# A change to a kernel

A Trainium2 kernel in raw Bass. Each change is traced through the code before it is run; then its result is given, and at the end why.

## The inputs

From the reference program:

~~~python
D_MODEL = 1024
BATCH = 1
SEQ = 1024
DEPTH = 2
DEC_BATCH = 8
DEC_SEQ = 1
PAST_LEN = 1024
PAGE_SIZE = 128
N_MIXERS = 2
N_ATTN_LAYERS = (DEPTH + N_MIXERS - 1) // N_MIXERS
N_RET_LAYERS = DEPTH // N_MIXERS
ATTN_HEAD_DIM = 64
ATTN_HEADS = D_MODEL // ATTN_HEAD_DIM
ATTN_KV_HEADS = 4
WINDOW = 128
ROPE_THETA = 10000.0
RET_KEY_DIM = 256
RET_HEADS = D_MODEL // RET_KEY_DIM
RET_VALUE_DIM = 2 * RET_KEY_DIM
RET_CHUNK = 128
D_FF = 256 * ((8 * D_MODEL // 3 + 255) // 256)
CONV_WIDTH = 3
LN_EPS = 1e-5
GN_EPS = 1e-5
DEEPNORM_ALPHA = (2.0 * DEPTH) ** 0.25
DEEPNORM_BETA = (8.0 * DEPTH) ** -0.25
kernel_name = 'swa_sink_retention_convffn_step'
_drawn_inputs = setup_inputs
def setup_inputs(seed: int = 0) -> dict:
    key = jax.random.key(seed)
    ks = jax.random.split(key, 20)
    def nrm(k, shape, scale):
        return jax.random.normal(k, shape, jnp.float32) * scale
    qkv_dim = (ATTN_HEADS + 2 * ATTN_KV_HEADS) * ATTN_HEAD_DIM
    ret_in_dim = 2 * RET_HEADS * RET_KEY_DIM + 2 * RET_HEADS * RET_VALUE_DIM
    return {
        'x_prompt': nrm(ks[0], (BATCH, SEQ, D_MODEL), 1.0),
        'x_sample': nrm(ks[1], (DEC_BATCH, DEC_SEQ, D_MODEL), 1.0),
        'cache_k_win': nrm(ks[2], (N_ATTN_LAYERS, DEC_BATCH, WINDOW, ATTN_KV_HEADS, ATTN_HEAD_DIM), 1.0),
        'cache_v_win': nrm(ks[3], (N_ATTN_LAYERS, DEC_BATCH, WINDOW, ATTN_KV_HEADS, ATTN_HEAD_DIM), 1.0),
        'state_ret': nrm(ks[4], (N_RET_LAYERS, DEC_BATCH, RET_HEADS, RET_KEY_DIM, RET_VALUE_DIM), 0.1),
        'state_conv': nrm(ks[5], (DEPTH, DEC_BATCH, CONV_WIDTH - 1, D_FF), 1.0),
        'attn_w_qkv': nrm(ks[6], (N_ATTN_LAYERS, D_MODEL, qkv_dim), D_MODEL ** -0.5),
        'attn_sinks': nrm(ks[7], (N_ATTN_LAYERS, ATTN_HEADS), 0.5),
        'attn_w_o': nrm(ks[8], (N_ATTN_LAYERS, ATTN_HEADS * ATTN_HEAD_DIM, D_MODEL), DEEPNORM_BETA * (ATTN_HEADS * ATTN_HEAD_DIM) ** -0.5),
        'ret_w_in': nrm(ks[9], (N_RET_LAYERS, D_MODEL, ret_in_dim), D_MODEL ** -0.5),
        'ret_w_o': nrm(ks[10], (N_RET_LAYERS, RET_HEADS * RET_VALUE_DIM, D_MODEL), DEEPNORM_BETA * (RET_HEADS * RET_VALUE_DIM) ** -0.5),
        'ffn_w_in': nrm(ks[11], (DEPTH, D_MODEL, 2 * D_FF), D_MODEL ** -0.5),
        'ffn_conv_w': nrm(ks[12], (DEPTH, CONV_WIDTH, D_FF), CONV_WIDTH ** -0.5),
        'ffn_conv_b': nrm(ks[13], (DEPTH, D_FF), 0.02),
        'ffn_w_out': nrm(ks[14], (DEPTH, D_FF, D_MODEL), DEEPNORM_BETA * D_FF ** -0.5),
        'ln_mix_g': 1.0 + nrm(ks[15], (DEPTH, D_MODEL), 0.02),
        'ln_mix_b': nrm(ks[16], (DEPTH, D_MODEL), 0.02),
        'ln_ffn_g': 1.0 + nrm(ks[17], (DEPTH, D_MODEL), 0.02),
        'ln_ffn_b': nrm(ks[18], (DEPTH, D_MODEL), 0.02),
    }
def setup_inputs(seed=0):
    import zlib
    import numpy as np
    out = dict(_drawn_inputs(seed))
    spreads = {}
    factors = {'attn_sinks': 46.471, 'ffn_conv_b': 8.0}
    for name, (base, spread) in spreads.items():
        noise = np.random.default_rng([zlib.crc32(name.encode()), seed]).standard_normal(out[name].shape)
        drawn = base * np.exp(spread * noise) if base else spread * noise
        out[name] = __import__('jax').numpy.asarray(drawn.astype(out[name].dtype))
    for name, factor in factors.items():
        out[name] = (out[name] * factor).astype(out[name].dtype)
    return out
~~~

## The kernel

This version passes the check below. Parts that the changes do not touch are left out, as marked.

~~~python
import math
import numpy as np
import concourse.bass as bass
from concourse import mybir
from contextlib import ExitStack
F32 = mybir.dt.float32
F32R = mybir.dt.float32r
ALU = mybir.AluOpType
ACT = mybir.ActivationFunctionType
AXX = mybir.AxisListType.X
P = 128
D = 1024
# ... lines 13 to 15 left out
KT = D // P
NCH = 3
CH = TOK // NCH
HD = 64
NG = 4
GH = 4
W = 128
NB = SEQ // W
RH = 4
RK = 256
# ... lines 26 to 39 left out
NI = RH * NB
BATCH = 3
LN_0MIX, LN_0FFN, LN_1MIX, LN_1FFN = range(4)
def columns(c):
    return slice(c * CH, (c + 1) * CH)
# ... lines 45 to 152 left out
    bank, before, held = {}, {}, {}
# ... lines 154 to 173 left out
        bank[key] = b
        before[key] = held.get(b)
# ... lines 176 to 212 left out
RET_SEMS = ("m_in dec_in cq0 cq1 cv cg0 cg1 turned q_hi q_lo v_hi v_lo k_hi k_lo inner inn i_hi i_lo kv state out_ "
            "s_hi s_lo stats small root ga back ob ob_hi ob_lo oh_out ol_out st_in0 st_in1 st_out0 st_out1 decay outer "
            "x_in x_ing masks rows x_part x_sum xv xv_out vb x_o x_stats x_small x_root x_ga x_back xo xo_hi xo_lo xoh_out xol_out "
            "s_out oin0 oin1 oin2 oin3 oin4 oin5").split()
def after(eng, sem, value):
    if value > 0:
        eng.wait_ge(sem, value)
# ... lines 220 to 223 left out
def last_columns(half):
    part = slice(half * CH // 2, (half + 1) * CH // 2)
    return slice(2 * CH + part.start, 2 * CH + part.stop), part
def att_bank(g, q):
    if q < 8 or (g == NG - 1 and q < 16):
        return q % 2
    return (0, 1, 5)[q % 3] if g == NG - 1 else (0, 1, 3, 4)[q % 4]
# ... lines 231 to 236 stand in the diff
    pass
def build(nc, A):
    ctx = ExitStack()
    with ctx:
        K = Kit()
        K.A = A
# ... lines 243 to 249 stand in the diff
                size = 4 * math.prod(shape[1:])
                t = nc.alloc_sbuf_tensor_at(name, shape, dt, offset=here[0], align_bytes=32)
                here[0] += (size + 31) // 32 * 32
                assert here[0] <= TOP, (name, here[0])
                return t
            return sb
        sb = place(BASE)
        K.raw = sb("raw", [P, RAW, SLAB])
        K.wh = sb("wh", [P, 6, SLAB], F32R)
        K.wl = sb("wl", [P, 6, SLAB], F32R)
        K.xh = sb("xh", [P, KT, TOK], F32R)
        K.xl = sb("xl", [P, KT, TOK], F32R)
        K.y = sb("y", [P, KT, TOK])
        K.ident = sb("ident", [P, P])
        K.ones = sb("ones", [P, P])
        K.gbs = sb("gbs", [P, 4, 2, KT])
        K.eps = sb("eps", [P, 1])
        K.warm = sb("warm", [P, 1])
        K.taps = sb("taps", [P, FT * 4])
        K.past = sb("past", [P, FT, 2, NS])
        K.cout = sb("cout", [P, FT * 10])
        sb = place(REGION)
        K.ab = sb("f_ab", [P, 3, 2 + TOK])
        K.cv = sb("f_cv", [P, 3, CH])
        K.hh = sb("f_hh", [P, 2, 2, TOK], F32R)
        K.hl = sb("f_hl", [P, 2, 2, TOK], F32R)
        K.ms = sb("n_ms", [P, CH])
        K.sq = sb("n_sq", [P, KT, CH])
        sb = place(REGION)
        K.a_v = sb("a_v", [P, VR, HD])
        K.a_vf = sb("a_vf", [P, HD])
        K.a_vs = sb("a_vs", [NS, HD])
        K.a_qk = sb("a_qk", [P, 2, 384])
        K.a_prob = sb("a_prob", [P, 2, GH, 2 * W])
        K.a_st = sb("a_st", [P, 8, GH])
        K.a_pt = sb("a_pt", [P, 2, GH * W])
        K.a_oh = sb("a_oh", [P, 2, TOK], F32R)
        K.a_ol = sb("a_ol", [P, 2, TOK], F32R)
        K.a_sq = sb("a_sq", [HD, 5, NS])
        K.a_kc = sb("a_kc", [HD, NS, W])
        K.a_vc = sb("a_vc", [P, NS, HD])
        K.a_ss = sb("a_ss", [P, 32])
        K.a_new = sb("a_new", [32, NS + 1])
        K.a_of = sb("a_of", [P, 2, NS])
        K.a_sp = sb("a_sp", [32, W + 1])
        K.a_sst = sb("a_sst", [32, 8])
        K.a_spt = sb("a_spt", [P, 32])
        K.a_dg = sb("a_dg", [32, 32])
        K.a_pn = sb("a_pn", [NS, 32])
        K.mask = sb("mask", [P, 2 * W])
        K.sinkb = sb("sinkb", [P, NG * GH])
        K.sinkc = sb("sinkc", [32, NG])
        K.same = sb("same", [32, NS])
        sb("a_gap", [P, 1152])
        K.a_t1 = sb("a_t1", [P, 2, 320])
        K.a_t2 = sb("a_t2", [P, 2, 320])
        K.a_sm = sb("a_sm", [P, GH, 2 * W])
        K.a_qh = sb("a_qh", [P, 256], F32R)
        K.a_ql = sb("a_ql", [P, 256], F32R)
        K.a_kh = sb("a_kh", [P, KR * W], F32R)
        K.a_kl = sb("a_kl", [P, KR * W], F32R)
        K.cosT = sb("cosT", [P, NB + 1, 32])
        K.sinT = sb("sinT", [P, NB + 1, 32])
        sb = place(REGION)
        K.cosR = sb("cosR", [P, TOK])
        K.sinR = sb("sinR", [P, TOK])
        K.prod = sb("p_prod", [P, 4, CH])
        K.rot = sb("p_rot", [P, 2, 2, CH])
        K.plain = sb("p_plain", [P, 2, CH])
        K.obh = sb("r_obh", [P, 4, W], F32R)
        K.obl = sb("r_obl", [P, 4, W], F32R)
        K.ga = sb("r_ga", [P, RV])
        K.ob = K.ga[:, :].rearrange("p (a n) -> p a n", a=4)
        K.xv = sb("r_xv", [NS, RV])
        K.xu = sb("r_xu", [NS, RV])
        K.xo = sb("r_xo", [P, 4, NS])
        K.xoh = sb("r_xoh", [P, 4, NS], F32R)
        K.xol = sb("r_xol", [P, 4, NS], F32R)
        K.xs = sb("r_xs", [P, 2, NT, NS])
        K.st6 = sb("r_st6", [P, 6])
        K.st = sb("r_st", [P, 8])
        K.xst6 = sb("r_xst6", [NS, 6])
        K.xst = sb("r_xst", [NS, 8])
        K.dec = sb("r_dec", [P, 2, W + 5])
        K.state = sb("r_state", [P, 2, RV])
        K.s0 = sb("r_s0", [P, 2, 2, RV])
        K.vb = sb("r_vb", [P, RV])
        K.cxq = sb("r_cxq", [P, 2, 4, W])
        K.cxv = sb("r_cxv", [P, 4, W])
        K.cxg = sb("r_cxg", [P, 2, 4, W])
        K.kdh = sb("r_kdh", [P, RK], F32R)
        K.kdl = sb("r_kdl", [P, RK], F32R)
        K.inn = sb("r_inn", [P, W])
        K.ih = sb("r_ih", [P, W], F32R)
        K.il = sb("r_il", [P, W], F32R)
        K.qm = sb("r_qm", [P, 2, NS, NS])
        K.k16 = sb("r_k16", [P, 2, NS])
        K.m8 = sb("r_m8", [P, NS, NS])
# ... lines 348 to 358 stand in the diff
                sync_engine(sp, K)
            @block.tensor
            def _(pe):
                tensor_engine(pe, K)
            @block.scalar
            def _(act):
# ... lines 365 to 373 left out
def accumulate(pe, out, terms):
    n = len(terms)
    for k, (ah, al, bh, bl) in enumerate(terms):
        pe.matmul(out, ah, bh, start=(k == 0), stop=False)
        pe.matmul(out, ah, bl, start=False, stop=False)
        mm = pe.matmul(out, al, bh, start=False, stop=(k == n - 1))
    return mm
def tensor_engine(pe, K):
    S, T, R, bank = K.S, K.T, K.R, K.bank
    wh, wl, xh, xl, ident = K.wh, K.wl, K.xh, K.xl, K.ident
    def tile(s, k):
        kk = slice(k * P, (k + 1) * P)
# ... lines 386 to 390 left out
    def up_job(key, s, ch):
        free(key)
        c = columns(ch)
        accumulate(pe, bank[BANK[key]][:, 0:CH], [(*tile(s, k), xh[:, k, c], xl[:, k, c]) for k in range(KT)])\
            .then_inc(S["jobs"], 1)
    def up_half(key, s, ch, half):
# ... lines 397 to 399 left out
        for k in range(4 * half, 4 * half + 4):
# ... lines 401 to 403 left out
            mm = pe.matmul(out, al, xh[:, k, c], start=False, stop=(k == KT - 1))
        if half:
            mm.then_inc(S["jobs"], 1)
# ... lines 407 to 413 left out
    def var(u):
# ... lines 415 to 417 left out
        for k in range(2):
            mm = pe.matmul(b[:, 0:CH], K.ones[:, :], K.sq[:, k, :], start=(k == 0), stop=(k == 1))
        mm.then_inc(S["n_var"], 1)
# ... lines 421 to 428 left out
    def last_var(half):
        b, c = bank[LAST_BANK[half]], slice(half * CH // 2, (half + 1) * CH // 2)
        pe.wait_ge(S["n_sum2"], 12 + half)
        pe.wait_ge(S["n_inv"], 11)
        for k in range(2):
            mm = pe.matmul(b[:, c], K.ones[:, :], K.sq[:, k, c], start=(k == 0), stop=(k == 1))
        mm.then_inc(S["n_var"], 1)
    def attention(g):
# ... lines 437 to 441 left out
        def project(b):
# ... lines 443 to 452 left out
            t = slice(b * W, b * W + m)
            terms = []
            for k in range(KT):
                kk = slice(k * P, (k + 1) * P)
                terms.append((xh[:, k, t], xl[:, k, t], wh[:, 0:3, kk], wl[:, 0:3, kk]))
            accumulate(pe, o, terms).then_inc(S["jobs"], 1)
        def turn(b):
# ... lines 460 to 465 left out
            if b < NB:
                for j in range(3):
                    t = pe.transpose(bank[2][:, j * P:(j + 1) * P], K.a_qk[:, b % 2, j * P:(j + 1) * P], ident[:, :])
            else:
                for j in range(5):
                    t = pe.transpose(bank[2][0:HD, j * NS:(j + 1) * NS], K.a_qk[0:NS, b % 2, j * HD:(j + 1) * HD],
                                     ident[0:NS, 0:NS])
            t.then_inc(T["back"], 1)
        def scores(b):
# ... lines 475 to 482 left out
            for j in range(2):
                q = slice(W * j, W * j + W)
                for k0, at, n in pieces:
                    passes = ((K.a_qh, K.a_kh), (K.a_qh, K.a_kl), (K.a_ql, K.a_kh))
                    for n_pass, (qs, ks) in enumerate(passes):
                        for odd in range(2):
                            r = slice(HD * odd, HD * odd + HD)
                            mm = pe.matmul(bank[3 + odd][:, j * 256 + at:j * 256 + at + n], qs[r, q], ks[r, k0:k0 + n],
                                           start=(n_pass == 0), stop=(n_pass == 2))
            mm.then_inc(T["score"], 1)
        def turn_probs(b):
# ... lines 494 to 496 left out
            for t in range(0 if b else 1, 2):
                for h in range(GH):
                    mm = pe.transpose(bank[5 + t][:, h * W:(h + 1) * W], K.a_prob[:, b % 2, h, t * W:(t + 1) * W], ident[:, :])
            mm.then_inc(T["pt"], 1)
        def values(b):
# ... lines 502 to 505 left out
            for t in range(first, 2):
                for odd in range(2):
                    mm = pe.matmul(bank[7][HD * odd:HD * odd + HD, 0:2 * W], K.a_v[:, (b - 1 + t) % VR, :],
                                   K.a_pt[:, t, :].rearrange("p (j h n) -> p j h n", j=2, h=2)[:, :, odd, :],
                                   start=(t == first), stop=(t == 1))
            mm.then_inc(T["heads"], 1)
# ... lines 512 to 518 left out
        def sample_turn():
            pe.wait_ge(T["s_scc"], 3 * g + 3)
            pe.transpose(bank[2][0:32, 0:W], K.a_ss[:, :], ident[:, :])
            pe.matmul(bank[2][0:32, W:W + 1], ident[0:32, 0:32], K.a_new[:, NS:NS + 1], start=True, stop=True)\
                .then_inc(T["s_tr"], 1)
        def sample_turn_probs():
# ... lines 525 to 528 left out
            pe.transpose(bank[5][:, 0:32], K.a_sp[:, 0:W], ident[0:32, 0:32])
            pe.matmul(bank[6][0:NS, 0:32], K.same[:, :], K.a_dg[:, :], start=True, stop=True).then_inc(T["s_pt"], 1)
        def sample_values():
            pe.wait_ge(T["s_ptc"], 2 * g + 2)
            pe.matmul(bank[2][0:HD, 0:32], K.a_vs[:, :], K.a_pn[:, :], start=True, stop=False)
            for b in range(NS):
                mm = pe.matmul(bank[2][0:HD, b:32:NS], K.a_vc[:, b, :], K.a_spt[:, b:32:NS], start=False, stop=(b == NS - 1))
            mm.then_inc(T["s_o"], 1)
        def down(q0, q1):
            for q in range(q0, q1):
# ... lines 539 to 549 left out
                c, f = columns(ch), slice(ft * P, (ft + 1) * P)
                accumulate(pe, out, [(wh[:, 3 + k, f], wl[:, 3 + k, f], K.a_oh[:, k, c], K.a_ol[:, k, c]) for k in range(2)])\
# ... lines 552 to 595 left out
        for half in range(2):
# ... lines 597 to 619 left out
    def ffn_down(L, n):
# ... lines 621 to 624 left out
        for q in range(24):
# ... lines 626 to 628 left out
            c, f = columns(ch), slice(ft * P, (ft + 1) * P)
            accumulate(pe, bank[BANK[key]][:, 0:CH],
                       [(wh[:, SLOT[s + k], f], wl[:, SLOT[s + k], f], K.hh[:, n % 2, k, c], K.hl[:, n % 2, k, c])
                        for k in range(2)]).then_inc(S["jobs"], 1)
    def ffn_last(L, q):
# ... lines 634 to 642 left out
        c, f = columns(ch), slice(ft * P, (ft + 1) * P)
        s = f_down(L, n)
        accumulate(pe, bank[BANK[key]][:, 0:CH],
# ... lines 646 to 684 left out
    def ret_out(key):
# ... lines 686 to 697 left out
        for k in range(4):
            f = slice((2 * k + ft % 2) * P, (2 * k + ft % 2 + 1) * P)
            x = (4 * h + k) % KT
            terms.append((wh[:, SLOT[s], f], wl[:, SLOT[s], f], xh[:, x, c], xl[:, x, c]))
        accumulate(pe, out, terms).then_inc(S["jobs"], 1)
# ... lines 703 to 708 left out
    turned, inner_bank, kvB, uB, xB = bank[3], bank[4], bank[5], bank[6], bank[7]
    def turn(i):
        h, n = divmod(i, NB)
        pe.wait_ge(R[f"cq{i % 2}"], 16 * (i // 2) + 16)
        pe.wait_ge(R["cv"], 16 * i + 16)
        after(pe, R["ob"], i - 1)
        if n == 1:
            pe.wait_ge(R["xv"], h + 1)
        if n == 2 and h:
# ... lines 718 to 739 stand in the diff
        pe.wait_ge(R["v_lo"], i + 1)
        after(pe, R["state"], 2 * i + j)
        kk = slice(j * W, (j + 1) * W)
        accumulate(pe, kvB[:, :], [(K.kdh[:, kk], K.kdl[:, kk], K.vh[:, :], K.vl[:, :])]).then_inc(R["kv"], 1)
    def rows(h):
        pe.wait_ge(R["x_in"], 16 * h + 16)
        after(pe, R["ob"], NB * h)
        for j in range(4):
            mm = pe.transpose(turned[0:NS, j * W:(j + 1) * W], K.xs[:, h % 2, 4 + j, :], ident[:, :])
        mm.then_inc(R["rows"], 1)
    def output(i):
        n = i % NB
        pe.wait_ge(R["i_lo"], i + 1)
# ... lines 753 to 758 stand in the diff
    def sample_out(i):
        h, b = divmod(i, NB)
        pe.wait_ge(R["masks"], h + 1)
        pe.wait_ge(R["outer"], 2 * i + 2)
        if b == 0:
            after(pe, R["x_sum"], h)
        for half in range(2):
            c = slice(half * RV // 2, (half + 1) * RV // 2)
            for j in range(2):
                at = 32 * (2 * half + j)
                mm = pe.matmul(xB[at:at + NS, c], K.qm[:, j, b, :], K.s0[:, i % 2, j, c], start=(b == 0), stop=(b == NS - 1))
        mm.then_inc(R["x_o"], 1)
    def sample_back(h):
        pe.wait_ge(R["x_ga"], h + 1)
        pe.wait_ge(R["ob"], min(NB * (h + 1) + 1, NI))
        for j in range(4):
            mm = pe.transpose(turned[:, j * NS:(j + 1) * NS], K.xv[:, j * W:(j + 1) * W], ident[0:NS, 0:NS])
        mm.then_inc(R["x_back"], 1)
    def period(i):
        h, n = divmod(i, NB)
        live = i < NI
        if live:
            turn(i)
# ... lines 782 to 791 stand in the diff
            if n == 0:
                rows(h)
        fill(FILL[i][2])
        if live:
            output(i)
        if n == 1 and h:
# ... lines 798 to 811 left out
    for half in range(2):
        last_var(half)
def scalar_engine(act, K):
    A, S, T, R, bank = K.A, K.S, K.T, K.R, K.bank
    xh, y = K.xh, K.y
    split = [0]
    def split_hi(s):
# ... lines 819 to 822 left out
        act.activation(K.wh[:, SLOT[s], :], K.raw[:, s % RAW, :], ACT.Copy).then_inc(S["hi_done"], 1)
# ... lines 824 to 839 left out
    def normal(u, half):
        c, L = columns(u % NCH), u // NCH
        act.wait_ge(S["n_scaled"], 2 * u + half + 1)
        for k in range(4 * half, 4 * half + 4):
            a = act.activation(y[:, k, c], y[:, k, c], ACT.Identity, bias=K.gbs[:, L, 1, k:k + 1], scale=K.gbs[:, L, 0, k:k + 1])
        a.then_inc(S["n_x"], 1)
        if L < LN_1FFN:
            act.wait_ge(S["n_x"], 2 * u + half + 1)
            act.activation(xh[:, 4 * half:4 * half + 4, c], y[:, 4 * half:4 * half + 4, c], ACT.Copy).then_inc(S["n_hi"], 1)
# ... lines 849 to 857 left out
    def last_normal(half):
        c, _ = last_columns(half)
        for k in range(LAST_ACT[half]):
            if k % 4 == 0:
                act.wait_ge(S["n_scaled"], 22 + 2 * half + k // 4)
            a = act.activation(y[:, k, c], y[:, k, c], ACT.Identity, bias=K.gbs[:, LN_1FFN, 1, k:k + 1],
                               scale=K.gbs[:, LN_1FFN, 0, k:k + 1])
        a.then_inc(S["n_x"], 1)
    def x_hi(n):
        at, to = PIECES[n]
        act.wait_ge(S[f"x_in{n}"], 16)
        act.activation(xh[:, :, at:to], y[:, :, at:to], ACT.Copy).then_inc(S["x_hi"], 1)
    def attention(g):
        last = g == NG - 1
        def v_in(b):
            act.wait_ge(S["jobs"], J["qkv", g, b])
            if b < NB:
                after(act, T["heads"], NB * g + max(b - 4, 0))
                act.activation(K.a_v[:, b % VR, :], bank[b % 2][:, 320:384], ACT.Copy).then_inc(T["v_in"], 1)
            if b == NB - 1:
                after(act, T["kv_out"], 64 * g)
                act.activation(K.a_vf[:, :], bank[b % 2][:, 320:384], ACT.Copy).then_inc(T["v_fp"], 1)
            if b == NB:
                after(act, T["s_o"], g)
                act.activation(K.a_vs[:, :], bank[b % 2][0:NS, 320:384], ACT.Copy).then_inc(T["v_fp"], 1)
        def t_hi(b):
            act.wait_ge(T["back"], (NB + 1) * g + b + 1)
            if b < NB:
                after(act, T["score"], NB * g + b)
                act.activation(K.a_qh[:, :], bank[2][:, 0:256], ACT.Copy).then_inc(T["t_hi"], 1)
                act.activation(K.a_kh[:, b % KR * W:(b % KR + 1) * W], bank[2][:, 256:384], ACT.Copy).then_inc(T["t_hi"], 1)
# ... lines 889 to 897 left out
        def pt_in(b):
            act.wait_ge(T["pt"], NB * g + b + 1)
            after(act, T["heads"], NB * g + b)
            for t in range(0 if b else 1, 2):
                a = act.activation(K.a_pt[:, t, :], bank[5 + t][:, :], ACT.Copy)
            a.then_inc(T["pt_in"], 1)
        def heads_hi(b):
# ... lines 905 to 907 left out
            for h in range(2):
                r = slice(HD * h, HD * h + HD)
                a = act.activation(K.a_oh[r, :, b * W:(b + 1) * W],
                                   bank[7][r, 0:2 * W].rearrange("p (j n) -> p j n", j=2), ACT.Copy)
# ... lines 912 to 938 left out
        act.activation(K.a_sp[:, :], bank[2][0:32, 0:W + 1], ACT.Exp, bias=K.a_sst[:, 2:3], scale=HD ** -0.5,
# ... lines 940 to 946 left out
        act.activation(K.a_oh[:, :, SEQ:TOK], K.a_of[:, :, :], ACT.Copy).then_inc(T["s_oh"], 1)
# ... lines 948 to 952 left out
    def a_in(L, t, ch):
# ... lines 954 to 957 left out
        act.activation(K.ab[:, t % 3, 2 + ch * CH:2 + (ch + 1) * CH], bank[BANK["up", L, t, 0, ch]][:, 0:CH], ACT.Copy)\
# ... lines 959 to 963 left out
    def h_hi(L, t, ch):
# ... lines 965 to 969 left out
        act.activation(K.hh[:, t // 2 % 2, t % 2, columns(ch)], K.cv[:, cv_of(t, ch), :], ACT.Copy).then_inc(S["h_hi"], 1)
# ... lines 971 to 1029 left out
    def plain_out(h, j, ch):
# ... lines 1031 to 1034 left out
        act.activation(K.plain[:, n % 2, :], bank[BANK[key]][:, 0:CH], ACT.Copy if j < 8 else ACT.Silu).then_inc(S["plain"], 1)
# ... lines 1036 to 1062 left out
            project(0, j, ch)
            if ch == 2:
                split_upto(J["p", 0, j, ch])
    def values_hi(i):
        h = i // NB
        if i % NB == 0:
# ... lines 1069 to 1080 stand in the diff
    def gated_hi(i):
        act.wait_ge(R["ob"], i + 1)
        after(act, R["oh_out"], 16 * i)
        act.activation(K.obh[:, :, :], K.ob[:, :, :], ACT.Copy).then_inc(R["ob_hi"], 1)
        act.wait_ge(R["ob_hi"], i + 1)
        act.dma_start(o_rows(A["scr_oh"], i), K.obh[:, :, :].bitcast(F32)).then_inc(R["oh_out"], 16)
# ... lines 1087 to 1092 left out
    def decay(i):
        h = i // NB
        act.wait_ge(R[f"st_in{i % 2}"], 16 * (i // 2) + 16)
        act.activation(K.s0[:, i % 2, :, :], K.s0[:, i % 2, :, :], ACT.Copy, scale=K.dec[:, h % 2, W + 4:W + 5])\
            .then_inc(R["decay"], 1)
    def sample_rows(h):
        act.wait_ge(R["rows"], h + 1)
        act.activation(K.xv[:, :], bank[3][0:NS, :], ACT.Copy).then_inc(R["xv"], 1)
# ... lines 1101 to 1112 left out
    def sample_gated(h):
        rows = slice(4 * h, 4 * h + 4)
        act.wait_ge(R["xo"], h + 1)
        after(act, R["xoh_out"], 16 * h)
        act.activation(K.xoh[:, :, :], K.xo[:, :, :], ACT.Copy).then_inc(R["xo_hi"], 1)
# ... lines 1118 to 1121 left out
    def state_hi(i):
        act.wait_ge(R["state"], 2 * i + 2)
        act.wait_ge(R["out_"], i + 1)
        act.activation(K.sh[:, :, :], K.state[:, :, :], ACT.Copy).then_inc(R["s_hi"], 1)
# ... lines 1126 to 1132 left out
    def period(i):
        h, n = divmod(i, NB)
        live = i < NI
        if live:
            values_hi(i)
        fill(FILL[i][0])
        if live:
# ... lines 1140 to 1145 left out
        if live:
# ... lines 1147 to 1159 left out
        if live and n < NB - 1:
            state_hi(i)
        if live:
            heads_root(i)
        fill(FILL[i][3])
        if live and n == NB - 1:
# ... lines 1166 to 1170 left out
    act.activation(K.warm[:, :], K.eps[:, :], ACT.Copy)
# ... lines 1172 to 1191 left out
    for half in range(2):
        last_squares(half)
    normal(10, 0)
    for half in range(2):
        last_root(half)
        last_normal(half)
def vector_engine(dve, K):
    S, T, R, bank = K.S, K.T, K.R, K.bank
    xh, xl, y, ident = K.xh, K.xl, K.y, K.ident
    split = [0]
    def split_lo(s):
        dve.wait_ge(S["hi_done"], s + 1)
        dve.tensor_tensor(K.wl[:, SLOT[s], :], K.raw[:, s % RAW, :], K.wh[:, SLOT[s], :].bitcast(F32), ALU.subtract)\
# ... lines 1205 to 1210 left out
    def add(key):
# ... lines 1212 to 1219 left out
        if kind == "ao" and key[1] == 0 or kind == "dn" and key[2] == 0 or kind == "o" and key[1] == 0:
            dve.scalar_tensor_tensor(t, t, ALPHA, bank[b][:, 0:CH], ALU.mult, ALU.add).then_inc(S["yadd"], 1)
# ... lines 1222 to 1225 left out
    def centre(u):
        c = columns(u % NCH)
        dve.wait_ge(S["n_mean"], u + 1)
        dve.tensor_tensor(y[:, :, c], y[:, :, c], every(bank[ln_bank(u)[0]][:, 0:CH]), ALU.subtract).then_inc(S["n_cent"], 1)
# ... lines 1230 to 1239 left out
    def scale(u):
        b, c = bank[ln_bank(u)[1]], columns(u % NCH)
        dve.wait_ge(S["n_inv"], u + 1)
        for half in range(2):
            k = slice(4 * half, 4 * half + 4)
            dve.tensor_tensor(y[:, k, c], y[:, k, c], b[:, 0:CH].rearrange("p (a n) -> p a n", a=1).to_broadcast([P, 4, CH]),
                              ALU.mult).then_inc(S["n_scaled"], 1)
    def normal_lo(u):
        c = columns(u % NCH)
        for half in range(2):
            k = slice(4 * half, 4 * half + 4)
            dve.wait_ge(S["n_hi"], 2 * u + half + 1)
            dve.tensor_tensor(xl[:, k, c], y[:, k, c], xh[:, k, c].bitcast(F32), ALU.subtract).then_inc(S["n_lo"], 1)
    def x_lo(n):
        at, to = PIECES[n]
        dve.wait_ge(S["x_hi"], n + 1)
        dve.tensor_tensor(xl[:, :, at:to], y[:, :, at:to], xh[:, :, at:to].bitcast(F32), ALU.subtract).then_inc(S["x_lo"], 1)
    def attention(g):
        last = g == NG - 1
        def rope(b):
# ... lines 1260 to 1270 left out
            dve.tensor_tensor(a1, src, cs.to_broadcast([m, 5, 2, 32]), ALU.mult)
            dve.tensor_tensor(a2[:, :, 1, :], src[:, :, 0, :], sn.to_broadcast([m, 5, 32]), ALU.mult)
            dve.scalar_tensor_tensor(a2[:, :, 0, :], src[:, :, 1, :], -1.0, sn.to_broadcast([m, 5, 32]),
                                     ALU.mult, ALU.mult).then_inc(T["rope_t"], 1)
        def t_lo(b):
            if b < NB:
                dve.wait_ge(T["t_hi"], 2 * (NB * g + b) + 2)
                dve.tensor_tensor(K.a_ql[:, :], bank[2][:, 0:256], K.a_qh[:, :].bitcast(F32), ALU.subtract).then_inc(T["t_lo"], 1)
                kk = slice(b % KR * W, (b % KR + 1) * W)
                dve.tensor_tensor(K.a_kl[:, kk], bank[2][:, 256:384], K.a_kh[:, kk].bitcast(F32), ALU.subtract)\
# ... lines 1281 to 1285 left out
        def shift(b):
# ... lines 1287 to 1300 left out
            dve.tensor_scalar(st[:, 2, :], st[:, 1, :], -1.0, None, ALU.mult).then_inc(T["small"], 1)
            dve.tensor_tensor(st[:, 3, :], sk, st[:, 1, :], ALU.subtract).then_inc(T["small"], 1)
# ... lines 1303 to 1316 left out
        def sample_copy():
            dve.wait_ge(T["s_sc"], g + 1)
            dve.tensor_copy(K.a_ss[:, :], bank[3][:, 0:32]).then_inc(T["s_scc"], 1)
            dve.tensor_tensor(K.a_new[:, 0:NS], bank[4][0:32, 0:NS], K.same[:, :], ALU.mult).then_inc(T["s_scc"], 1)
            dve.wait_ge(T["s_scc"], 3 * g + 2)
            dve.reduce_sum(K.a_new[:, NS:NS + 1], K.a_new[:, 0:NS], AXX).then_inc(T["s_scc"], 1)
        def sample_shift():
# ... lines 1324 to 1327 left out
            dve.tensor_scalar(sst[:, 1:2], sst[:, 0:1], HD ** -0.5, skc, ALU.mult, ALU.max).then_inc(T["s_mx"], 1)
            dve.wait_ge(T["s_mx"], 3 * g + 1)
            dve.tensor_scalar(sst[:, 2:3], sst[:, 1:2], -1.0, None, ALU.mult).then_inc(T["s_mx"], 1)
            dve.tensor_tensor(sst[:, 3:4], skc, sst[:, 1:2], ALU.subtract).then_inc(T["s_mx"], 1)
        def sample_probs():
# ... lines 1333 to 1338 left out
            dve.tensor_scalar(K.a_sp[:, :], K.a_sp[:, :], sst[:, 7:8], None, ALU.mult).then_inc(T["dchain"], 1)
            dve.wait_ge(T["dchain"], 4 * g + 4)
            dve.tensor_scalar(K.a_dg[:, :], ident[0:32, 0:32], K.a_sp[:, W:W + 1], None, ALU.mult).then_inc(T["s_p"], 1)
# ... lines 1342 to 1345 left out
        def sample_heads_lo():
            dve.wait_ge(T["s_oh"], g + 1)
            dve.tensor_tensor(K.a_ol[:, :, SEQ:TOK], K.a_of[:, :, :], K.a_oh[:, :, SEQ:TOK].bitcast(F32), ALU.subtract)\
               .then_inc(T["s_ol"], 1)
        def sample_heads():
            dve.wait_ge(T["s_o"], g + 1)
            for h in range(2):
                dve.tensor_copy(K.a_of[HD * h:HD * h + HD, :, :],
                                bank[2][0:HD, 0:32].rearrange("p (j h b) -> p h j b", j=2, h=2)[:, h, :, :]).then_inc(T["s_of"], 1)
# ... lines 1355 to 1394 left out
        if last:
# ... lines 1396 to 1398 left out
            scale(0)
# ... lines 1400 to 1407 left out
    def conv(L, t, ch):
# ... lines 1409 to 1417 left out
        x = dve.tensor_scalar(v[:, 0:m], a[:, c0:c0 + m], tap(0), tap(3), ALU.mult, ALU.add)
        if m < CH:
            x = dve.tensor_scalar(v[:, m:CH], K.past[:, t, 0, :], tap(0), tap(3), ALU.mult, ALU.add)
        x.then_inc(S["conv"], 1)
        dve.wait_ge(S["conv"], 3 * i + 1)
        x = dve.scalar_tensor_tensor(v[:, 0:m], a[:, c0 + 1:c0 + 1 + m], tap(1), v[:, 0:m], ALU.mult, ALU.add)
        if m < CH:
            x = dve.scalar_tensor_tensor(v[:, m:CH], K.past[:, t, 1, :], tap(1), v[:, m:CH], ALU.mult, ALU.add)
        x.then_inc(S["conv"], 1)
        dve.wait_ge(S["conv"], 3 * i + 2)
        dve.scalar_tensor_tensor(v[:, :], a[:, c0 + 2:c0 + 2 + CH], tap(2), v[:, :], ALU.mult, ALU.add).then_inc(S["conv"], 1)
        if ch == NCH - 1:
            dve.tensor_copy(K.cout[:, 10 * t:10 * t + 10], a[:, SEQ:TOK + 2]).then_inc(S["keep"], 1)
    def gate(L, t, ch):
# ... lines 1432 to 1435 left out
        dve.tensor_tensor(v, v, bank[BANK["up", L, t, 1, ch]][:, 0:CH], ALU.mult).then_inc(S["gate"], 1)
# ... lines 1437 to 1445 left out
    def ffn(L, u):
        dve.wait_ge(S["f_in"], 32 * (L + 1))
        inverse_root(u + 1)
        scale(u + 1)
# ... lines 1450 to 1458 left out
        scale(u + 2)
# ... lines 1460 to 1488 left out
    def last_chunks(key, u):
# ... lines 1490 to 1498 left out
        scale(u)
# ... lines 1500 to 1509 left out
    def rotate(n):
# ... lines 1511 to 1515 left out
        for m, (x, t) in enumerate(((even, K.cosR), (odd, K.sinR), (odd, K.cosR), (even, K.sinR))):
            dve.tensor_tensor(K.prod[:, m, :], x, t[:, c], ALU.mult).then_inc(S["prod"], 1)
# ... lines 1518 to 1522 left out
    def ret_batch(u):
# ... lines 1524 to 1526 left out
        scale(u + 1)
# ... lines 1528 to 1533 left out
        scale(u + 2)
# ... lines 1535 to 1539 left out
        split_upto(J["p", 0, 4, 2])
        for j, ch in jobs[15:]:
            if ch == 2:
                split_upto(J["p", 0, j, ch])
    def rows(i):
        h = i // NB
# ... lines 1546 to 1558 stand in the diff
    def gated(i):
# ... lines 1560 to 1567 stand in the diff
        after(dve, R["s_lo"], rows_of_state(i))
        if n:
            dve.scalar_tensor_tensor(K.state[:, j, :], K.state[:, j, :], K.dec[:, h % 2, W + 3:W + 4], bank[5][:, :],
                                     ALU.mult, ALU.add).then_inc(R["state"], 1)
        else:
            after(dve, R["s_out"], 16 * h)
            dve.tensor_copy(K.state[:, j, :], bank[5][:, :]).then_inc(R["state"], 1)
    def outer(i):
        dve.wait_ge(R["decay"], i + 1)
        dve.wait_ge(R["vb"], 16 * i + 16)
        for j in range(2):
            dve.scalar_tensor_tensor(K.s0[:, i % 2, j, :], K.vb[:, :], K.k16[:, j, i % NB:i % NB + 1], K.s0[:, i % 2, j, :],
                                     ALU.mult, ALU.add).then_inc(R["outer"], 1)
    def masks(h):
# ... lines 1582 to 1585 left out
        for j in range(2):
            dve.tensor_tensor(K.qm[:, j, :, :], K.m8[:, :, :], K.xs[:, h % 2, j:j + 1, :].to_broadcast([P, NS, NS]), ALU.mult)
        dve.tensor_scalar(K.k16[:, :, :], K.xs[:, h % 2, 2:4, :], RK ** -0.5, None, ALU.mult).then_inc(R["masks"], 1)
        dve.wait_ge(R["masks"], h + 1)
    def norm(i):
        d = K.dec[:, i // NB % 2, :]
# ... lines 1592 to 1596 left out
        dve.tensor_scalar(K.st[:, 2:3], K.st[:, 1:2], d[:, W + 1:W + 2], EPS, ALU.mult, ALU.add).then_inc(R["small"], 1)
    def norm_rest(i):
        d = K.dec[:, i // NB % 2, :]
# ... lines 1600 to 1602 left out
        dve.tensor_scalar(K.st[:, 5:6], K.st[:, 4:5], d[:, W + 2:W + 3], None, ALU.mult).then_inc(R["small"], 1)
# ... lines 1604 to 1606 left out
        dve.tensor_scalar(K.ga[:, :], bank[6][:, :], K.st[:, 0:1], K.st[:, 5:6], ALU.subtract, ALU.mult).then_inc(R["ga"], 1)
    def sample_norm(h):
        c0, c1 = slice(0, RV // 2), slice(RV // 2, RV)
# ... lines 1610 to 1623 left out
    def sample_norm_rest(h):
# ... lines 1625 to 1627 left out
        dve.tensor_scalar(K.xv[:, :], K.xu[:, :], K.xst[:, 0:1], K.xst[:, 4:5], ALU.subtract, ALU.mult)\
           .then_inc(R["x_ga"], 1)
    def sample_gated(h):
# ... lines 1631 to 1633 left out
        dve.tensor_tensor(K.xo[:, :, :], bank[3][:, 0:4 * NS].rearrange("p (a n) -> p a n", a=4), K.xs[:, h % 2, 8:12, :],
                          ALU.mult).then_inc(R["xo"], 1)
        dve.wait_ge(R["xo_hi"], h + 1)
        after(dve, R["xol_out"], 16 * h)
        dve.tensor_tensor(K.xol[:, :, :], K.xo[:, :, :], K.xoh[:, :, :].bitcast(F32), ALU.subtract).then_inc(R["xo_lo"], 1)
# ... lines 1639 to 1644 left out
    def period(i):
        h, n = divmod(i, NB)
        live = i < NI
        if live:
            rows(i)
        if n == 1 and live:
            masks(h)
        if n == 1 and h:
            sample_norm(h - 1)
# ... lines 1654 to 1663 stand in the diff
        fill(FILL[i][1])
        if live:
            update(i, 1)
        if FILL[i][1]:
            split_upto(J[FILL[i][1][-1]])
        if 1 <= i <= NI:
# ... lines 1670 to 1673 left out
        if live:
            norm(i)
        fill(FILL[i][3])
        if live:
# ... lines 1678 to 1699 left out
    for half in range(2):
        c, part = last_columns(half)
        mean = bank[ln_bank(11)[0]][:, part].rearrange("p (a n) -> p a n", a=1).to_broadcast([P, KT, CH // 2])
        dve.tensor_tensor(y[:, :, c], y[:, :, c], mean, ALU.subtract).then_inc(S["n_cent"], 1)
    dve.wait_ge(S["n_inv"], 11)
    c = columns(1)
    dve.tensor_tensor(y[:, 0:4, c], y[:, 0:4, c], r10.rearrange("p (a n) -> p a n", a=1).to_broadcast([P, 4, CH]), ALU.mult)\
       .then_inc(S["n_scaled"], 1)
    for half in range(2):
# ... lines 1709 to 1713 left out
    for half in range(2):
# ... lines 1715 to 1719 left out
        for k in (slice(0, 4), slice(4, 8)):
            dve.tensor_tensor(y[:, k, c], y[:, k, c], r.rearrange("p (a n) -> p a n", a=1).to_broadcast([P, 4, CH // 2]),
                              ALU.mult).then_inc(S["n_scaled"], 1)
def pool_engine(pool, K):
    S, T, R = K.S, K.T, K.R
    def split_lo(s):
        pool.wait_ge(S["hi_done"], s + 1)
        pool.tensor_tensor(K.wl[:, SLOT[s], :], K.raw[:, s % RAW, :], K.wh[:, SLOT[s], :].bitcast(F32), ALU.subtract)\
            .then_inc(S["lo_pool"], 1)
    def attention(g):
        def key(q):
            return "ao", g, q
        def add_rope(b):
# ... lines 1733 to 1739 left out
            def twice(t):
                return t[0:m, b % 2, 256:320].rearrange("m (a n) -> m a n", a=1).to_broadcast([m, 2, HD])
            pool.tensor_tensor(K.a_qk[0:m, b % 2, 256:384].rearrange("m (a n) -> m a n", a=2), twice(K.a_t1), twice(K.a_t2),
                               ALU.add).then_inc(T["qk"], 1)
        def probs(b):
            pool.wait_ge(T["inv"], NB * g + b + 1)
            k0 = 0 if b else W
            pool.tensor_tensor(K.a_prob[:, b % 2, :, k0:], K.a_prob[:, b % 2, :, k0:],
                               K.a_st[:, 7, :].rearrange("p (h a) -> p h a", a=1).to_broadcast([P, GH, 2 * W - k0]),
                               ALU.mult).then_inc(T["probs"], 1)
# ... lines 1750 to 1785 left out
    def h_lo(L, t, ch):
# ... lines 1787 to 1789 left out
        pool.tensor_tensor(K.hl[:, t // 2 % 2, t % 2, columns(ch)], v, k.bitcast(F32), ALU.subtract).then_inc(S["h_lo"], 1)
# ... lines 1791 to 1802 left out
    def rotate(n):
        pool.wait_ge(S["prod"], 4 * n + 4)
        after(pool, S[f"out_r{n % 2}"], 16 * (n // 2))
        pool.tensor_tensor(K.rot[:, n % 2, 0, :], K.prod[:, 0, :], K.prod[:, 1, :], ALU.subtract).then_inc(S["rot"], 1)
        pool.tensor_tensor(K.rot[:, n % 2, 1, :], K.prod[:, 2, :], K.prod[:, 3, :], ALU.add).then_inc(S["rot"], 1)
    rotated = [0]
    def fill(jobs):
        for key in jobs:
            if key[0] == "p" and key[2] in (1, 3):
                rotate(rotated[0])
# ... lines 1813 to 1819 stand in the diff
    def gated_lo(i):
        pool.wait_ge(R["ob_hi"], i + 1)
        after(pool, R["ol_out"], 16 * i)
        pool.tensor_tensor(K.obl[:, :, :], K.ob[:, :, :], K.obh[:, :, :].bitcast(F32), ALU.subtract).then_inc(R["ob_lo"], 1)
    def period(i):
# ... lines 1825 to 1858 left out
    for k in range(4, KT):
        pool.tensor_tensor(K.y[:, k, c], K.y[:, k, c], K.cv[:, 0, :], ALU.mult).then_inc(S["n_ps"], 1)
    for k in range(4, KT):
        pool.wait_ge(S["n_ps"], k - 3)
        x = pool.tensor_scalar(K.y[:, k, c], K.y[:, k, c], K.gbs[:, LN_1FFN, 0, k:k + 1], K.gbs[:, LN_1FFN, 1, k:k + 1],
                               ALU.mult, ALU.add)
    x.then_inc(S["n_px"], 1)
    for half in range(2):
        c, _ = last_columns(half)
        pool.wait_ge(S["n_scaled"], 23 + 2 * half)
        for k in range(LAST_ACT[half], KT):
            x = pool.tensor_scalar(K.y[:, k, c], K.y[:, k, c], K.gbs[:, LN_1FFN, 0, k:k + 1], K.gbs[:, LN_1FFN, 1, k:k + 1],
                                   ALU.mult, ALU.add)
# ... lines 1872 to 1875 left out
def sync_engine(sp, K):
    A, S, T, R = K.A, K.S, K.T, K.R
# ... lines 1878 to 1896 left out
        sp.dma_start(K.a_kc[:, :, :], kcg).then_inc(T["cache_in"], 16)
        sp.dma_start(K.a_vc[:, :, :], A["vcache"][g]).then_inc(T["cache_in"], 16)
    def chunk(h, part, n):
        return A["scr"][NT * h + 4 * part:NT * h + 4 * part + 4].rearrange("a p n -> p a n")[:, :, n * W:(n + 1) * W]
    def queries(i):
        h, n = divmod(i, NB)
# ... lines 1903 to 1909 stand in the diff
        h, n = divmod(i, NB)
        if n == 0:
            for e in range(2):
                sp.wait_ge(S[f"out_p{e}"], 16 * (12 * h + 6))
        after(sp, R["turned"], i)
        sp.dma_start(K.cxv[:, :, :], chunk(h, 1, n)).then_inc(R["cv"], 16)
# ... lines 1916 to 1918 left out
    def gates(i):
# ... lines 1920 to 1923 left out
        after(sp, R["ob"], i - 1)
        sp.dma_start(K.cxg[:, i % 2, :, :], chunk(h, 2, n)).then_inc(R[f"cg{i % 2}"], 16)
# ... lines 1926 to 1928 left out
    def decays(h):
        after(sp, R["ga"], NB * (h - 1))
        after(sp, R["decay"], NB * (h - 1))
        sp.dma_start(K.dec[:, h % 2, :], A["dec"][h]).then_inc(R["dec_in"], 16)
# ... lines 1933 to 1956 left out
    def period(i):
        h, n = divmod(i, NB)
        live = i < NI
# ... lines 1960 to 1965 left out
        if live:
# ... lines 1967 to 1996 left out
        if live:
# ... lines 1998 to 2005 left out
    def table(n, t, sem):
        sp.dma_start(t[tuple([slice(None)] * len(t.shape))], A[n]).then_inc(sem, 16)
    piece(0)
    slabs_to(3)
    sp.dma_start(K.ident[:, :], A["ident"]).then_inc(S["c_in"], 16)
# ... lines 2011 to 2049 left out
    for half in range(2):
        sp.wait_ge(S["n_x"], 19 + half)
        y_out(slice(4 * half, 4 * half + 4), columns(0))
    sp.wait_ge(S["n_x"], 21)
    y_out(slice(0, 4), columns(1))
    sp.wait_ge(S["n_px"], 1)
    y_out(slice(4, KT), columns(1))
    sp.wait_ge(S["n_x"], 22)
    y_out(slice(0, KT), last_columns(0)[0])
    sp.wait_ge(S["n_px"], 2)
    y_out(slice(LAST_ACT[1], KT), last_columns(1)[0])
    sp.wait_ge(S["n_x"], 23)
    y_out(slice(0, LAST_ACT[1]), last_columns(1)[0])
    sp.wait_ge(S["y_out"], 16 * 7)
    sp.wait_ge(T["win_out"], 32)
def tables():
    f = np.float32
    pos = np.concatenate([np.arange(SEQ), np.full(NS, SEQ)]).astype(f)
    half = HD // 2
# ... lines 2069 to 2074 left out
    angle = (f(1.0) / (f(10000.0) ** np.linspace(0.0, 1.0, RK // 2, dtype=f))).astype(f)
# ... lines 2076 to 2080 left out
    dec = np.zeros((RH, P, W + 5), f)
    for h in range(RH):
        lg = np.log1p(-(2.0 ** (-5.0 - h)))
        inner = np.exp(-lg * (i + 1.0))[:, None] * (i[:, None] <= i[None, :]) * RK ** -0.5
        dec[h, :, 0:W] = inner
        dec[h, :, W] = np.exp(lg * (W - 1.0 - i)) * RK ** -0.5
        dec[h, :, W + 1] = np.exp(2 * lg * (i + 1.0))
        dec[h, :, W + 2] = np.exp(lg * (i + 1.0))
        dec[h, :, W + 3] = np.exp(lg * W)
        dec[h, :, W + 4] = np.exp(lg)
    eye = np.eye(NS, dtype=f)
    return {
        "ident": np.eye(P, dtype=f), "ones": np.full((P, P), 1.0 / D, f),
        "cosT": by_block(ca), "sinT": by_block(sa), "mask": mask,
        "cosR": np.cos(angr).astype(f), "sinR": np.sin(angr).astype(f), "dec": dec,
# ... lines 2096 to 2179 left out
~~~

## The check

Each version is built for the chip and then run in the instruction-level simulator with its race detector on. The run must end, and the outputs must be finite and agree with the reference within bounds. A version can fail by a data race, a semaphore race, a deadlock, NaN or inf, wrong values, a read of memory that it has not written, or a refusal by the build. The simulator fills memory that was never written with NaN and refuses most reads of bytes that still belong to an earlier tile.

## Change 1, to the kernel above

~~~diff
--- before.py
+++ after.py
@@ -231,6 +231,10 @@
 def att_before(g, q):
     same = [r for r in range(q) if att_bank(g, r) == att_bank(g, q)]
     return same[-1] if same else None
+def halves(t):
+    return t.rearrange("p (j a n) -> p j a n", a=2, n=HD)
+def turned_halves(K):
+    return K.two[:, :, 0:RK].rearrange("p a (j n) -> p j a n", n=HD)
 PIECES = ((0, W), (W, 3 * W), (3 * W, 6 * W), (6 * W, TOK))
 KR, VR = 3, 6
 class Kit:
@@ -243,7 +247,10 @@
         K.S = {n: ctx.enter_context(nc.semaphore(n)) for n in SEMS}
         K.T = {n: ctx.enter_context(nc.semaphore("a_" + n)) for n in ATT_SEMS}
         K.R = {n: ctx.enter_context(nc.semaphore("r_" + n)) for n in RET_SEMS}
-        K.bank = [ctx.enter_context(nc.psum_tensor(f"bank{n}", [P, 512], F32)) for n in range(8)]
+        low = [ctx.enter_context(nc.psum_tensor(f"bank{n}", [P, 512], F32)) for n in range(3)]
+        K.two = ctx.enter_context(nc.psum_tensor("bank34", [P, 2, 512], F32))
+        high = [ctx.enter_context(nc.psum_tensor(f"bank{n}", [P, 512], F32)) for n in range(5, 8)]
+        K.bank = [*low, K.two[:, 0, :], K.two[:, 1, :], *high]
         def place(at):
             here = [at]
             def sb(name, shape, dt=F32):
@@ -348,11 +355,11 @@
         sb = place(BASE + 4 * SLAB * (RAW + 4))
         K.sh = sb("r_sh", [P, 2, RV], F32R)
         K.vh = sb("r_vh", [P, RV], F32R)
-        K.qkh = sb("r_qkh", [P, 4, W], F32R)
+        K.qkh = sb("r_qkh", [P, 2, W], F32R)
         sb = place(BASE + 4 * SLAB * (RAW + 6 + 4))
         K.sl = sb("r_sl", [P, 2, RV], F32R)
         K.vl = sb("r_vl", [P, RV], F32R)
-        K.qkl = sb("r_qkl", [P, 4, W], F32R)
+        K.qkl = sb("r_qkl", [P, 2, W], F32R)
         with nc.Block() as block:
             @block.sync
             def _(sp):
@@ -718,22 +725,26 @@
             pe.wait_ge(R["xo"], h)
         after(pe, R["inn"], i)
         for j in range(2):
-            pe.transpose(inner_bank[:, j * W:(j + 1) * W], K.cxq[:, i % 2, 2 + j, :], ident[:, :])
+            pe.transpose(turned[:, RK + j * W:RK + (j + 1) * W], K.cxq[:, i % 2, 2 + j, :], ident[:, :])
         for j in range(4):
-            mm = pe.transpose(turned[:, j * W:(j + 1) * W], K.cxv[:, j, :], ident[:, :])
+            for half in range(2):
+                r = slice(HD * half, HD * half + HD)
+                mm = pe.transpose(K.two[:, half, HD * j:HD * j + HD], K.cxv[r, j, :], ident[r, r])
         mm.then_inc(R["turned"], 1)
     def inner(i):
-        pe.wait_ge(R["q_lo"], i + 1)
         pe.wait_ge(R["k_lo"], i + 1)
-        accumulate(pe, inner_bank[:, 2 * W:3 * W],
-                   [(K.qkh[:, 2 + j, :], K.qkl[:, 2 + j, :], K.qkh[:, j, :], K.qkl[:, j, :]) for j in range(2)])\
-            .then_inc(R["inner"], 1)
+        for j in range(2):
+            mm = pe.matmul(inner_bank[:, 3 * W:4 * W], K.cxq[:, i % 2, 2 + j, :], K.cxq[:, i % 2, j, :],
+                           start=(j == 0), stop=(j == 1))
+        mm.then_inc(R["inner"], 1)
     def back(i):
         pe.wait_ge(R["ga"], i + 1)
         if i + 1 < NI:
-            pe.wait_ge(R["v_lo"], i + 2)
+            pe.wait_ge(R["inn"], i + 2)
         for j in range(4):
-            mm = pe.transpose(turned[:, j * W:(j + 1) * W], K.ga[:, j * W:(j + 1) * W], ident[:, :])
+            for half in range(2):
+                r = slice(HD * half, HD * half + HD)
+                mm = pe.transpose(K.two[:, half, HD * j:HD * j + HD], K.ga[r, j * W:(j + 1) * W], ident[r, r])
         mm.then_inc(R["back"], 1)
     def update(i, j):
         pe.wait_ge(R["k_lo"], i + 1)
@@ -753,6 +764,7 @@
         after(pe, R["ga"], i)
         terms = [(K.ih[:, :], K.il[:, :], K.vh[:, :], K.vl[:, :])]
         if n:
+            pe.wait_ge(R["q_lo"], i + 1)
             pe.wait_ge(R["s_lo"], rows_of_state(i))
             terms += [(K.qkh[:, j, :], K.qkl[:, j, :], K.sh[:, j, :], K.sl[:, j, :]) for j in range(2)]
         accumulate(pe, uB[:, :], terms).then_inc(R["out_"], 1)
@@ -782,10 +794,10 @@
         fill(FILL[i][0])
         if live:
             inner(i)
+        if live:
+            update(i, 0)
         if 1 <= i <= NI:
             back(i - 1)
-        if live:
-            update(i, 0)
         fill(FILL[i][1])
         if live:
             update(i, 1)
@@ -1069,12 +1081,12 @@
             act.wait_ge(R["dec_in"], 16 * h + 16)
         act.wait_ge(R["turned"], i + 1)
         after(act, R["out_"], i)
-        act.activation(K.vh[:, :], bank[3][:, :], ACT.Copy).then_inc(R["v_hi"], 1)
-        act.activation(K.kdh[:, :], bank[4][:, 0:RK], ACT.Copy, scale=K.dec[:, h % 2, W:W + 1]).then_inc(R["k_hi"], 1)
+        act.activation(halves(K.vh[:, :]), turned_halves(K), ACT.Copy).then_inc(R["v_hi"], 1)
+        act.activation(K.kdh[:, :], bank[3][:, RK:], ACT.Copy, scale=K.dec[:, h % 2, W:W + 1]).then_inc(R["k_hi"], 1)
     def queries_hi(i):
         act.wait_ge(R[f"cq{i % 2}"], 16 * (i // 2) + 16)
         after(act, R["out_"], i)
-        act.activation(K.qkh[:, :, :], K.cxq[:, i % 2, :, :], ACT.Copy).then_inc(R["q_hi"], 1)
+        act.activation(K.qkh[:, :, :], K.cxq[:, i % 2, 0:2, :], ACT.Copy).then_inc(R["q_hi"], 1)
     def inner_hi(i):
         act.wait_ge(R["inn"], i + 1)
         act.activation(K.ih[:, :], K.inn[:, :], ACT.Copy).then_inc(R["i_hi"], 1)
@@ -1546,13 +1558,14 @@
         if i % NB == 0:
             dve.wait_ge(R["dec_in"], 16 * h + 16)
         dve.wait_ge(R["v_hi"], i + 1)
-        dve.tensor_tensor(K.vl[:, :], bank[3][:, :], K.vh[:, :].bitcast(F32), ALU.subtract).then_inc(R["v_lo"], 1)
+        dve.tensor_tensor(halves(K.vl[:, :]), turned_halves(K), halves(K.vh[:, :].bitcast(F32)), ALU.subtract)\
+           .then_inc(R["v_lo"], 1)
         dve.wait_ge(R["k_hi"], i + 1)
-        dve.scalar_tensor_tensor(K.kdl[:, :], bank[4][:, 0:RK], K.dec[:, h % 2, W:W + 1], K.kdh[:, :].bitcast(F32),
+        dve.scalar_tensor_tensor(K.kdl[:, :], bank[3][:, RK:], K.dec[:, h % 2, W:W + 1], K.kdh[:, :].bitcast(F32),
                                  ALU.mult, ALU.subtract).then_inc(R["k_lo"], 1)
     def decayed(i):
         dve.wait_ge(R["inner"], i + 1)
-        dve.tensor_tensor(K.inn[:, :], bank[4][:, 2 * W:3 * W], K.dec[:, i // NB % 2, 0:W], ALU.mult).then_inc(R["inn"], 1)
+        dve.tensor_tensor(K.inn[:, :], bank[4][:, 3 * W:4 * W], K.dec[:, i // NB % 2, 0:W], ALU.mult).then_inc(R["inn"], 1)
     def inner_lo(i):
         dve.wait_ge(R["i_hi"], i + 1)
         dve.tensor_tensor(K.il[:, :], K.inn[:, :], K.ih[:, :].bitcast(F32), ALU.subtract).then_inc(R["i_lo"], 1)
@@ -1560,8 +1573,8 @@
         dve.wait_ge(R["back"], i + 1)
         dve.wait_ge(R[f"cg{i % 2}"], 16 * (i // 2) + 16)
         after(dve, R["ob_lo"], i)
-        dve.tensor_tensor(K.ob[:, :, :], bank[3][:, :].rearrange("p (a n) -> p a n", a=4), K.cxg[:, i % 2, :, :], ALU.mult)\
-           .then_inc(R["ob"], 1)
+        dve.tensor_tensor(halves(K.ga[:, :]), turned_halves(K),
+                          K.cxg[:, i % 2, :, :].rearrange("p j (a n) -> p j a n", a=2), ALU.mult).then_inc(R["ob"], 1)
     def update(i, j):
         h, n = divmod(i, NB)
         dve.wait_ge(R["kv"], 2 * i + j + 1)
@@ -1654,10 +1667,10 @@
         fill(FILL[i][0])
         if live:
             decayed(i)
+            update(i, 0)
         if 1 <= i <= NI:
             gated(i - 1)
         if live:
-            update(i, 0)
             inner_lo(i)
         if n == 1 and h:
             sample_norm_rest(h - 1)
@@ -1813,7 +1826,7 @@
                 rotated[0] += 1
     def queries_lo(i):
         pool.wait_ge(R["q_hi"], i + 1)
-        pool.tensor_tensor(K.qkl[:, :, :], K.cxq[:, i % 2, :, :], K.qkh[:, :, :].bitcast(F32), ALU.subtract).then_inc(R["q_lo"], 1)
+        pool.tensor_tensor(K.qkl[:, :, :], K.cxq[:, i % 2, 0:2, :], K.qkh[:, :, :].bitcast(F32), ALU.subtract).then_inc(R["q_lo"], 1)
     def state_lo(i):
         pool.wait_ge(R["s_hi"], rows_of_state(i) + 1)
         pool.tensor_tensor(K.sl[:, :, :], K.state[:, :, :], K.sh[:, :, :].bitcast(F32), ALU.subtract).then_inc(R["s_lo"], 1)
@@ -1903,7 +1916,7 @@
         if n == 0:
             for e in range(2):
                 sp.wait_ge(S[f"out_r{e}"], 16 * 3 * (h + 1))
-        after(sp, R["turned"], i - 1)
+        after(sp, R["inner"], i - 1)
         after(sp, R["q_lo"], i - 1)
         sp.dma_start(K.cxq[:, i % 2, :, :], chunk(h, 0, n)).then_inc(R[f"cq{i % 2}"], 16)
     def values(i):
~~~

### Trace

1. Hunks in order.
- `halves` and `turned_halves` are new view helpers.
- Banks 3 and 4 become one tensor `K.two` [P, 2, 512]; `K.bank[3]` and `K.bank[4]` are its slices.
- `qkh` and `qkl` shrink to [P, 2, W].
- `turn`: k goes to bank 3 columns 256:512. v goes by 64-row halves to columns 0:256 of banks 3 and 4.
- `inner`: an fp32 matmul straight from `cxq`, into bank 4 columns 384:512. The `q_lo` wait leaves.
- `back`: by halves, and its wait changes from `v_lo` to `inn`.
- `output` gains a `q_lo` wait for n > 0.
- PE and DVE run `update(i, 0)` before `back`/`gated(i-1)`.
- ACT, DVE and Pool operands follow the new places.
- The `cxq` load waits on `inner` instead of `turned`.

2. Bank list. `[*low, two0, two1, *high]` has 3 + 2 + 3 = 8 entries, with indices 5, 6, 7 kept. Three 2 KiB tensors precede `K.two`, so if placed in order its 4 KiB cover banks 3 and 4. `bank[3][0:NS, :]`, `bank[3][:, RK:]` and `bank[3 + odd][:, ...]` slice a [P, 512] view. Each matmul output stays within one `K.two[:, x, :]` row of 512 fp32.

3. Layout of v. `K.cxv[r, j, :]` is [64, 128] and `ident[r, r]` is a 64x64 identity, also for r = 64:128. The output is [128, 64] at `K.two[:, half, 64j:64j+64]`. Input and identity both start at partition 0 or 64. `turned_halves` has dims p, j=4, a=2, n=64 with column 512a + 64j + n. `halves(K.vh)` has column 128j + 64a + n. Feature 64a + n of tile j therefore lands where the full transpose put it. Three free dimensions per operand are used.

4. Do two row tiles write one bank together? Row tile 0 always writes bank 3 and row tile 64 always writes bank 4, in `turn` and in `back`. The k transposes use all 128 rows, so they share rows with either tile. The Trainium skill's PSUM page forbids different row tiles in the same bank at once; this split avoids that.

5. `back`/`gated` layout. `K.ga[r, jW:(j+1)W]` has time rows r, giving features x 64 times at `two[:, half, 64j]`. `gated` writes ga column 128j + 64a + n, so time = 64a + n. `cxg` viewed as p j a n agrees. `K.ob` is a view of `K.ga`, so `gated_hi` and `gated_lo` read the same bytes as before. The `back` wait still protects the ga reads. The DVE op has one PSUM input.

6. `inner` at i = 0. `cxq[:, 0, 2+j, :]` is k and `cxq[:, 0, j, :]` is q, the old operand order. `turn(0)` already waited `cq0` >= 16 on PE. The fp32 product is at least as fine as the three-term one. Output column 384:512 equals what `decayed` reads, `3 * W:4 * W`. Its start flag clears written bits of bank 4. Is v still being read there? `inner` waits `k_lo` >= i+1, and `k_lo` follows `v_lo` on DVE, a strict FIFO engine; `v_lo` itself waited `v_hi`. No reader of v remains.

7. `back(i-1)` overwrites v columns in both banks. In period i it waits `inn` >= (i-1)+2 = i+1, so `decayed(i)` has left bank 4. The removed `v_lo` >= i+1 is implied by `k_lo` >= i+1 in `inner(i)`, earlier on PE. Period 0 has no back. At period 32, `back(31)` has no such wait, yet `back(30)` waited `inn` >= 32 and no later `decayed` exists.

8. `turn(i+1)` waits `ob` >= i, which covers `gated(i-1)` reading both banks, and `inn` >= i+1. For i+1 = 9 it also waits `xv` >= 2. `rows(h)` writes bank 3 rows 0:8 over all 512 columns at n = 0 after `ob` >= 8h and after `k_lo`. `sample_back(h)` waits `ob` >= min(8(h+1)+1, 32). In the final period 33 this covers `gated(31)` before anything later takes bank 4. Bank assignments of `FILL` jobs are left out.

9. `cxq` reuse. The load for i = 2 waits `inner` >= 1 and `q_lo` >= 1. Slot 0 was read by `turn(0)`, `inner(0)`, `queries_hi(0)` and `queries_lo(0)`. `turn(0)` precedes `inner(0)` on PE, where matmuls complete in program order. Pool's read followed `q_hi`. All four readers are ordered. `cxv` still waits `turned`.

10. q halves. At n = 0 `output` uses no q. At n > 0 it waits `q_lo` >= i+1, which implies `q_hi`. `queries_hi(i)` waits `out_` >= i before overwriting. No printed reader uses index 2 or 3 of `qkh`.

11. Reordering and deadlock. PE `update(i, 0)` waits `k_lo`, `v_lo` and `state` >= 2i, all produced without `back(i-1)`. DVE `update(i, 0)` waits `kv` >= 2i+1 and `s_lo` of the previous state. `state_hi(i-1)` stands in ACT's period i-1 and waits `out_` >= i, from period i-1. Could Pool hold `state_lo(i-1)` behind `gated_lo(i-1)`? That would close a cycle through `ob`. Pool's period order is left out, so this cannot be settled; ACT's counterpart places the state split in the earlier period. DVE `decayed(i)` precedes `gated(i-1)`, so `back`'s `inn` wait can be met.

12. Reads against reads. After `v_hi`, ACT runs `k_hi` on `bank[3][:, RK:]`, while DVE runs `v_lo` on banks 3 and 4 with only a `v_hi` wait. Formerly k lay in bank 4 and v in bank 3. The PSUM page counts an ACT read beside a DVE read of one bank x quadrant as `PSUM_COLLISION` on silicon, and no printed line separates these two. They touch disjoint columns and neither writes, so it is no data race in the read/write sense. Only a detector that also counts pairs of reads would report it. This remains a real exposure.

13. Remaining: `dec` use in the earlier `update` is covered by the `dec_in` wait in `rows(i)`. SBUF only shrinks.

14. Weighing. Layout, counts and write-against-read orders all close. The riskiest new access is `back(i-1)` writing bank 4, closed by `pe.wait_ge(R["inn"], i + 2)`. What stays open is the `k_hi`/`v_lo` read pair in bank 3, which would appear as B at period 0 if reads are paired, and Pool's unseen order. The forecast is a pass with moderate confidence.

Verdict before the run: it passes the check (chance of passing: 62 in 100).

### Result

The version failed with a data race.

~~~text
PsumBankConflict: PSUM bank conflict (core 0): DVE READ(bank34) and the earlier Activation READ(bank34) both use PSUM bank 3, partitions 0-31, and nothing orders them: the earlier instruction is Activation instruction #850 and engine DVE is only synchronized with Activation instructions through #849.
Prior Instruction I-23099 : ACT Activation out=[dt.float32r@r_kdh_128_set:[[256, 128], [1, 256]]] in=[dt.float32@bank34_set+256:[[1024, 128], [1, 256]], 0, dt.float32@r_dec_121_set+128:[[266, 128], [1, 1]], 0] func=ActivationFunctionType.Copy  update:S[r_k_hi]++1
Current Instruction I-27921 : DVE TensorTensor wait:S[r_v_hi]>=1 out=[dt.float32r@r_vl_140_set:[[512, 128], [1, 512]]] in=[dt.float32@bank34_set:[[1024, 128], [64, 4], [512, 2], [1, 64]], dt.float32@r_vh_137_set:[[512, 128], [1, 512]]] op=AluOpType.subtract  update:S[r_v_lo]++1
~~~

## Trying a fix

Step 12 found it: Activation #850, the first `k_hi` read, meets the `v_lo` read in PSUM bank 3; `r_v_hi`>=1 reaches only #849. `v_lo` needs `k_hi` first. Step 10 missed that n = 0 `output` lets `queries_hi(i+1)` overwrite `qkh` under `queries_lo(i)`; its `q_lo` wait becomes unconditional.

~~~diff
--- before.py
+++ after.py
@@ -764,6 +764,6 @@
         after(pe, R["ga"], i)
         terms = [(K.ih[:, :], K.il[:, :], K.vh[:, :], K.vl[:, :])]
+        pe.wait_ge(R["q_lo"], i + 1)
         if n:
-            pe.wait_ge(R["q_lo"], i + 1)
             pe.wait_ge(R["s_lo"], rows_of_state(i))
             terms += [(K.qkh[:, j, :], K.qkl[:, j, :], K.sh[:, j, :], K.sl[:, j, :]) for j in range(2)]
@@ -1559,7 +1559,7 @@
             dve.wait_ge(R["dec_in"], 16 * h + 16)
         dve.wait_ge(R["v_hi"], i + 1)
+        dve.wait_ge(R["k_hi"], i + 1)
         dve.tensor_tensor(halves(K.vl[:, :]), turned_halves(K), halves(K.vh[:, :].bitcast(F32)), ALU.subtract)\
            .then_inc(R["v_lo"], 1)
-        dve.wait_ge(R["k_hi"], i + 1)
         dve.scalar_tensor_tensor(K.kdl[:, :], bank[3][:, RK:], K.dec[:, h % 2, W:W + 1], K.kdh[:, :].bitcast(F32),
                                  ALU.mult, ALU.subtract).then_inc(R["k_lo"], 1)
~~~

Both Activation reads of banks 3 and 4 finish before DVE reads them, and `k_hi` needs nothing from `v_lo`. The unconditional `q_lo` wait orders Pool's `qkh` read before `out_` and the next overwrite; the old `inner` had that wait at every n. The remaining risk is a cycle through Pool's unprinted order with `update(i, 0)` before `gated(i-1)`, or a bank conflict in later periods. A pass is more likely than not. Chance of passing: 80 in 100.

The patched version passed the check.

The run confirms the moved `k_hi` wait. The unconditional `q_lo` wait was not tested alone. "`output` lets `queries_hi(i+1)` overwrite `qkh`" claims too much: at n = 0 the printed lines show no wait, but Pool's and ACT's period orders are left out, and the failing run's message names only bank 3. Whether that hunk is needed is settled neither by the printed lines nor by the two runs. The version was not run on a chip.

## Why change 1 failed

The deciding rule stands in the message and in the Trainium skill's PSUM page: two engines on one bank and 32-partition quadrant at once collide, reads against reads and disjoint columns included. Before the change the `v_lo` and `k_hi` reads used different banks, v in bank 3 and k in bank 4, so no wait was needed.

On a chip the unordered pair is harmful when the reads overlap: the PSUM page measured ACT-read with VectorE-read raising `PSUM_COLLISION` and mostly returning wrong data. This kernel on a chip: not run.

The trace in hindsight. Step 12 had the pair and the rule, then set them aside: "so it is no data race in the read/write sense. Only a detector that also counts pairs of reads would report it." The message shows that the check does count a read pair in one bank. Nothing conditional remained: the pair is unordered from period 0, and step 14 should have ranked it first instead of forecasting a pass.

Step 7 holds: `back(31)` has no such wait and rests on `back(30)`, which waits `inn` >= 32. Step 10 did not ask what orders Pool's read of `qkh` at n = 0 before the next write; no result shows a fault there. Step 11's open question about Pool is not a fault the results show, and the patched version passed with that order unchanged.

To carry over. When a change moves an operand into another PSUM bank, list every TensorE, ScalarE and VectorE access to that bank and quadrant, reads included. Require that each pair on two engines is ordered, by a wait of its own or through other instructions, even on disjoint columns.
